# A change to a kernel

A Trainium2 kernel in Tile. Each change is traced through the code before it is run; then its result is given, and at the end why.

## The inputs

From the reference program:

~~~python
D_MODEL = 2048
BATCH = 1
SEQ = 256
DEPTH = 2
MEM_LEN = 256
N_HEADS = 12
MIX_WIDTH = 3 * D_MODEL // 4
HEAD_DIM = MIX_WIDTH // N_HEADS
DIFF_QK_DIM = HEAD_DIM // 2
N_KV_HEADS = 4
GQA_GROUP = N_HEADS // N_KV_HEADS
KV_WIDTH = N_KV_HEADS * HEAD_DIM
WINDOW = 128
BLOCK = 128
N_MEM_HEADS = 4
MEM_WIDTH = D_MODEL - MIX_WIDTH
MEM_HEAD_DIM = MEM_WIDTH // N_MEM_HEADS
D_FF = 4 * D_MODEL
N_BUCKETS = 32
MAX_DISTANCE = 128
RMS_EPS = 1e-6
NEG_INF = -1e30
N_LAYERS_A = (DEPTH + 1) // 2
N_LAYERS_B = DEPTH // 2
IN_A = 3 * MIX_WIDTH + MEM_WIDTH
IN_B = MIX_WIDTH + 2 * KV_WIDTH + MEM_WIDTH
kernel_name = "hybrid_diffattn_swa_sink_memxattn_encoder"
_drawn_inputs = setup_inputs
def setup_inputs(seed: int = 0) -> dict:
    key = jax.random.key(seed)
    ks = jax.random.split(key, 26)
    f32 = jnp.float32
    def w(k, shape, fan_in):
        return jax.random.normal(k, shape, f32) * fan_in ** -0.5
    def gain(k, shape):
        return 1.0 + 0.05 * jax.random.normal(k, shape, f32)
    x = jax.random.normal(ks[0], (BATCH, SEQ, D_MODEL), f32)
    mem = jax.random.normal(ks[1], (BATCH, MEM_LEN, D_MODEL), f32)
    offset = jax.random.randint(ks[2], (BATCH, 1), 0, 1024, dtype=jnp.int32)
    positions = offset + jnp.arange(SEQ, dtype=jnp.int32)[None, :]
    return {
        "x": x,
        "mem": mem,
        "positions": positions,
        "rel_bias": 0.5 * jax.random.normal(ks[3], (N_BUCKETS, N_HEADS), f32),
        "norm_attn": gain(ks[4], (DEPTH, D_MODEL)),
        "norm_mem": gain(ks[5], (DEPTH, D_MODEL)),
        "norm_mlp": gain(ks[6], (DEPTH, D_MODEL)),
        "w_in_a": w(ks[7], (N_LAYERS_A, D_MODEL, IN_A), D_MODEL),
        "a_q_norm": gain(ks[8], (N_LAYERS_A, DIFF_QK_DIM)),
        "a_k_norm": gain(ks[9], (N_LAYERS_A, DIFF_QK_DIM)),
        "a_lambda_q1": 0.1 * jax.random.normal(ks[10], (N_LAYERS_A, DIFF_QK_DIM), f32),
        "a_lambda_k1": 0.1 * jax.random.normal(ks[11], (N_LAYERS_A, DIFF_QK_DIM), f32),
        "a_lambda_q2": 0.1 * jax.random.normal(ks[12], (N_LAYERS_A, DIFF_QK_DIM), f32),
        "a_lambda_k2": 0.1 * jax.random.normal(ks[13], (N_LAYERS_A, DIFF_QK_DIM), f32),
        "a_subln": gain(ks[14], (N_LAYERS_A, HEAD_DIM)),
        "w_in_b": w(ks[15], (N_LAYERS_B, D_MODEL, IN_B), D_MODEL),
        "b_q_norm": gain(ks[16], (N_LAYERS_B, HEAD_DIM)),
        "b_k_norm": gain(ks[17], (N_LAYERS_B, HEAD_DIM)),
        "b_sink": 0.5 * jax.random.normal(ks[18], (N_LAYERS_B, N_HEADS), f32),
        "w_mem_kv": w(ks[19], (DEPTH, D_MODEL, 2 * MEM_WIDTH), D_MODEL),
        "m_q_norm": gain(ks[20], (DEPTH, MEM_HEAD_DIM)),
        "m_k_norm": gain(ks[21], (DEPTH, MEM_HEAD_DIM)),
        "w_out": w(ks[22], (DEPTH, MIX_WIDTH + MEM_WIDTH, D_MODEL), MIX_WIDTH + MEM_WIDTH),
        "w_up": w(ks[23], (DEPTH, D_MODEL, D_FF), D_MODEL),
        "w_down": w(ks[24], (DEPTH, D_FF, D_MODEL), D_FF),
    }
def setup_inputs(seed=0):
    import zlib
    import numpy as np
    out = dict(_drawn_inputs(seed))
    spreads = {}
    factors = {'norm_mem': 8.0,
     'a_lambda_q1': 8.0,
     'b_q_norm': 8.0,
     'b_k_norm': 8.0,
     'b_sink': 8.0,
     'm_q_norm': 8.0,
     'm_k_norm': 8.0,
     'a_lambda_q2': 3.134}
    for name, (base, spread) in spreads.items():
        noise = np.random.default_rng([zlib.crc32(name.encode()), seed]).standard_normal(out[name].shape)
        drawn = base * np.exp(spread * noise) if base else spread * noise
        out[name] = __import__('jax').numpy.asarray(drawn.astype(out[name].dtype))
    for name, factor in factors.items():
        out[name] = (out[name] * factor).astype(out[name].dtype)
    return out
~~~

## The kernel

This version passes the check below.

~~~python
import math
from collections import deque
from contextlib import ExitStack
import numpy as np
import concourse.bacc as bacc
import concourse.bass as bass
import concourse.tile as tile
from concourse import mybir
from concourse._compat import with_exitstack
from concourse.bass_utils import run_bass_kernel_spmd
from concourse.masks import make_identity
F32 = mybir.dt.float32
F32R = mybir.dt.float32r
BF16 = mybir.dt.bfloat16
I32 = mybir.dt.int32
AF = mybir.ActivationFunctionType
ALU = mybir.AluOpType
AX = mybir.AxisListType
P = 128
S = 256
D = 2048
KT = D // P
FF = 4 * D
EPS = 1e-6
NEG = -1e30
LOWEST = -3.0e38
LAM_INIT = 0.8 - 0.6 * math.exp(-0.3 * 0)
G_ATTN, G_MEM, G_MLP = 0, 2 * KT, 4 * KT
G_AQ, G_AK, G_BQ, G_BK = 96, 97, 98, 99
G_MQ, G_MK, G_SUB = 100, 102, 104
NG = 105
R_SINK = 256
NR = 268
@with_exitstack
def trunk(ctx: ExitStack, tc: tile.TileContext, xin, memin, pos, rel, gcol, rows,
          w_a, w_b, w_mem, w_out, w_up, w_down, out):
    nc = tc.nc
    cp = ctx.enter_context(tc.tile_pool(name="cp", bufs=1))
    wp = ctx.enter_context(tc.tile_pool(name="wp", bufs=4))
    xp = ctx.enter_context(tc.tile_pool(name="xp", bufs=1))
    tp = ctx.enter_context(tc.tile_pool(name="tp", bufs=1))
    pp = ctx.enter_context(tc.tile_pool(name="pp", bufs=4, space=bass.MemoryType.PSUM))
    dp = ctx.enter_context(tc.tile_pool(name="dp", bufs=1, space=bass.MemoryType.DRAM))
    uid = [0]
    def nm(s):
        uid[0] += 1
        return f"{s}{uid[0]}"
    def bank(tag="aux"):
        return pp.tile([P, 512], F32, tag=tag, name=nm(tag))
    def half(tag):
        return xp.tile([P, 2, 256], F32R, tag=tag, name=nm(tag), bufs=16 if tag == "x2" else 12)
    def blk(shape, dt):
        return xp.tile(shape, dt, tag="blk", name=nm("blk"), bufs=10)
    def big(shape):
        return xp.tile(shape, F32, tag="big", name=nm("big"), bufs=1)
    def t2k(shape, dt=F32):
        return tp.tile(shape, dt, tag="t2k", name=nm("t2k"), bufs=6)
    def t1k():
        return tp.tile([P, 256], F32, tag="t1k", name=nm("t1k"), bufs=4)
    def small(n):
        return tp.tile([P, n], F32, tag="sm", name=nm("sm"), bufs=24)
    def as32(t):
        return t.bitcast(F32)
    gc = cp.tile([P, NG], F32, name="gc")
    nc.sync.dma_start(gc, gcol)
    xT = cp.tile([P, KT, S], F32, name="xT")
    nc.scalar.preload_act_table_set("natural_log_exp_and_others")
    ident = cp.tile([P, P], F32, name="ident")
    make_identity(nc, ident)
    ones = cp.tile([P, P], F32, name="ones")
    nc.vector.memset(ones, 1.0)
    acc = cp.tile([P, S], F32, name="acc")
    r2 = cp.tile([P, S], F32, name="r2")
    gs = cp.tile([P, 5], F32, name="gs")
    neglam = cp.tile([P, 1], F32, name="neglam")
    rw = cp.tile([P, NR], F32, name="rw")
    def inv_sqrt(dst, src, n):
        y = small(n)
        nc.scalar.activation(y, src, AF.Ln)
        nc.scalar.activation(y, y, AF.Exp, scale=-0.5)
        e = small(n)
        nc.vector.tensor_tensor(e, y, y, op=ALU.mult)
        nc.vector.scalar_tensor_tensor(e, e, -0.5, src, op0=ALU.mult, op1=ALU.mult)
        nc.vector.scalar_tensor_tensor(dst, e, 1.5, y, op0=ALU.add, op1=ALU.mult)
    pending = deque()
    def tick(n=1):
        for _ in range(n if len(pending) < 24 else 2):
            if pending:
                pending.popleft()()
    def idle():
        pass
    def flush():
        while pending:
            pending.popleft()()
    def piece(src, parts=1):
        raw = wp.tile([P, 1024], F32, tag="raw", name=nm("raw"))
        hi = wp.tile([P, 1024], F32R, tag="hi", name=nm("hi"))
        lo = wp.tile([P, 1024], F32R, tag="lo", name=nm("lo"))
        n = 1024 // parts
        for i in range(parts):
            c = slice(i * n, (i + 1) * n)
            nc.sync.dma_start(raw[:, c], src[:, c])
            nc.scalar.copy(hi[:, c], raw[:, c])
            nc.vector.tensor_tensor(lo[:, c], raw[:, c], as32(hi)[:, c], op=ALU.subtract)
        return hi, lo
    def split_gain(hi, lo, src, g):
        nc.scalar.activation(hi, src, AF.Copy, scale=g)
        nc.vector.scalar_tensor_tensor(lo, src, g, as32(hi), op0=ALU.mult, op1=ALU.subtract)
    def split(hi, lo, src):
        nc.scalar.copy(hi, src)
        nc.vector.tensor_tensor(lo, src, as32(hi), op=ALU.subtract)
    def split_tok(hi, lo, src, g):
        split_gain(hi, lo, src, g)
    def make_x2(src, g, tag="x2"):
        t = half(tag)
        split_gain(t[:, 0, :], t[:, 1, :], src, g)
        return t
    def add_sq(k, src):
        if k == 0:
            nc.scalar.activation(acc, src, AF.Square)
        else:
            sq = t1k()
            nc.scalar.activation(sq, src, AF.Square)
            nc.gpsimd.tensor_tensor(acc, acc, sq, op=ALU.add)
    def tok_stats(st):
        ps = bank()
        for t in range(2):
            nc.tensor.matmul(ps[:, t:t + 1], lhsT=acc[:, t * P:(t + 1) * P], rhs=ones[:, 0:1], start=True, stop=True)
        e1 = small(2)
        nc.vector.tensor_scalar(e1, ps[:, 0:2], 1.0 / D, EPS, op0=ALU.mult, op1=ALU.add)
        nc.vector.tensor_scalar_mul(st[:, 0:2], e1, EPS)
        inv_sqrt(st[:, 2:4], e1, 2)
    def mlp_stats():
        ps = bank()
        nc.tensor.matmul(ps[:, 0:S], lhsT=ones, rhs=acc, start=True, stop=True)
        e1 = t1k()
        nc.vector.tensor_scalar(e1, ps[:, 0:S], 1.0 / D, EPS, op0=ALU.mult, op1=ALU.add)
        nc.vector.reciprocal(r2, e1)
    def chunk_tok(w, c, X2, before=None, parts=1):
        ps = [bank("mm") for _ in range(2)]
        for j in range(8):
            if before is not None:
                before(j)
            hi, lo = piece(w[c, j], parts if j < 2 else 1)
            for t in range(2):
                for kk in range(2):
                    k = 2 * j + kk
                    ws = slice(kk * 512, kk * 512 + 512)
                    xh = X2[k][:, 0, t * P:(t + 1) * P]
                    xl = X2[k][:, 1, t * P:(t + 1) * P]
                    nc.tensor.matmul(ps[t], lhsT=xh, rhs=hi[:, ws], start=(k == 0), stop=False)
                    nc.tensor.matmul(ps[t], lhsT=xl, rhs=hi[:, ws], start=False, stop=False)
                    nc.tensor.matmul(ps[t], lhsT=xh, rhs=lo[:, ws], start=False, stop=(k == KT - 1))
            tick()
        return ps
    def chunk_out(w, c, nj, x2_of, tag, steps=1, hold=0):
        ps = [bank(tag) for _ in range(4)]
        def mms(o, k, ws, hi, lo, x2):
            flat = x2.rearrange("p a s -> p (a s)")
            if k == 0:
                nc.tensor.matmul(ps[o], lhsT=hi[:, ws], rhs=flat, start=True, stop=False)
            nc.tensor.matmul(ps[o][:, 256:512], lhsT=lo[:, ws], rhs=x2[:, 0, :], start=False, stop=False)
            if k > 0:
                nc.tensor.matmul(ps[o], lhsT=hi[:, ws], rhs=flat, start=False, stop=(k == 2 * nj - 1))
        held = []
        for j in range(nj):
            hi, lo = piece(w[c, j])
            x2 = [x2_of(2 * j), x2_of(2 * j + 1)]
            if j >= nj - hold:
                held.append((j, hi, lo, x2))
                continue
            for kk in range(2):
                for o in range(4):
                    mms(o, 2 * j + kk, slice(kk * 512 + o * P, kk * 512 + (o + 1) * P), hi, lo, x2[kk])
            tick(steps)
        for o in range(4 if held else 0):
            for j, hi, lo, x2 in held:
                for kk in range(2):
                    mms(o, 2 * j + kk, slice(kk * 512 + o * P, kk * 512 + (o + 1) * P), hi, lo, x2[kk])
        return ps
    def norm_T(ps, st, nseg, g):
        dim = 512 // nseg
        qn = []
        ms = small(2 * nseg)
        rs = small(2 * nseg)
        for t in range(2):
            sq = t2k([P, 512])
            nc.scalar.activation(sq, ps[t], AF.Square)
            m = ms[:, t * nseg:(t + 1) * nseg]
            nc.vector.tensor_reduce(m, sq.rearrange("p (n d) -> p n d", d=dim), axis=AX.X, op=ALU.add)
            nc.vector.tensor_scalar(m, m, 1.0 / dim, st[:, t:t + 1], op0=ALU.mult, op1=ALU.add)
        inv_sqrt(rs, ms, 2 * nseg)
        for t in range(2):
            q = t2k([P, 512])
            nc.vector.tensor_tensor(q.rearrange("p (n d) -> p n d", d=dim), ps[t].rearrange("p (n d) -> p n d", d=dim),
                                    rs[:, t * nseg:(t + 1) * nseg].unsqueeze(2).broadcast_to([P, nseg, dim]), op=ALU.mult)
            qn.append(q)
        hi = blk([P, 4, S], F32R)
        lo = blk([P, 4, S], F32R)
        def tr(t):
            pt = bank()
            for h in range(4):
                nc.tensor.transpose(out=pt[:, h * P:(h + 1) * P], in_=qn[t][:, h * P:(h + 1) * P], identity=ident)
            v = pt.rearrange("p (h s) -> p h s", s=P)
            split_gain(hi[:, :, t * P:(t + 1) * P], lo[:, :, t * P:(t + 1) * P], v, g)
        pending.extendleft([lambda: tr(1), lambda: tr(0), idle])
        return hi, lo
    def val_f32(ps, st):
        v = blk([P, 2, 512], F32)
        for t in range(2):
            nc.scalar.activation(v[:, t, :], ps[t], AF.Copy, scale=st[:, 2 + t:3 + t])
        return v
    def val_split(ps, st):
        hi = blk([P, 2, 512], F32R)
        lo = blk([P, 2, 512], F32R)
        for t in range(2):
            split_tok(hi[:, t, :], lo[:, t, :], ps[t], st[:, 2 + t:3 + t])
        return hi, lo
    def transpose_p(p_of):
        pt = bank()
        for kt in range(2):
            for qt in range(2):
                nc.tensor.transpose(out=pt[:, kt * S + qt * P:kt * S + (qt + 1) * P], in_=p_of(qt)[:, kt * P:(kt + 1) * P], identity=ident)
        return pt
    def diff_head(hl, qT, kT, v, bias, H2, hg):
        box = {}
        def scores():
            box["s"] = []
            m = small(4)
            nm_ = small(4)
            sm = small(4)
            ps = [bank(), bank()]
            for qt in range(2):
                qs = slice(qt * P, (qt + 1) * P)
                for a, b in ((0, 0), (0, 1), (1, 0)):
                    for c in range(2):
                        r = slice(c * 64, c * 64 + 64)
                        nc.tensor.matmul(ps[c][:, qt * S:(qt + 1) * S], lhsT=qT[a][r, hl, qs], rhs=kT[b][r, hl, :],
                                         start=(a + b == 0), stop=(a == 1))
            for qt in range(2):
                s = t2k([P, 2, S])
                for c in range(2):
                    i = c * 2 + qt
                    nc.vector.tensor_tensor_reduce(s[:, c, :], ps[c][:, qt * S:(qt + 1) * S], bias[:, hg, qt, :], 1.0, LOWEST,
                                                   ALU.add, ALU.max, m[:, i:i + 1])
                    nc.vector.tensor_scalar_mul(nm_[:, i:i + 1], m[:, i:i + 1], -1.0)
                    nc.scalar.activation(s[:, c, :], s[:, c, :], AF.Exp, bias=nm_[:, i:i + 1], scale=1.0, accum_out=sm[:, i:i + 1])
                box["s"].append(s)
            box["sm"] = sm
        def values():
            sm = box["sm"]
            rec = small(2)
            nc.vector.reciprocal(rec, sm[:, 2:4])
            rho = small(2)
            nc.vector.scalar_tensor_tensor(rho, sm[:, 0:2], neglam[:, 0:1], rec, op0=ALU.mult, op1=ALU.mult)
            for qt in range(2):
                s = box["s"][qt]
                nc.vector.scalar_tensor_tensor(s[:, 0, :], s[:, 1, :], rho[:, qt:qt + 1], s[:, 0, :], op0=ALU.mult, op1=ALU.add)
            pt = transpose_p(lambda qt: box["s"][qt][:, 0, :])
            aT = t2k([P, 512])
            nc.scalar.copy(aT, pt)
            box["aT"] = aT
        def mix():
            sm = box["sm"]
            aT = box["aT"]
            po = bank()
            ss = small(2)
            for qt in range(2):
                o = po[:, qt * P:(qt + 1) * P]
                for kt in range(2):
                    nc.tensor.matmul(o, lhsT=aT[:, kt * S + qt * P:kt * S + (qt + 1) * P], rhs=v[:, kt, hl * P:(hl + 1) * P],
                                     start=(kt == 0), stop=(kt == 1))
                junk = t1k()
                nc.scalar.activation(junk[:, 0:P], o, AF.Square, accum_out=ss[:, qt:qt + 1])
            s2 = small(2)
            nc.vector.scalar_tensor_tensor(s2, sm[:, 0:2], EPS, sm[:, 0:2], op0=ALU.mult, op1=ALU.mult)
            nc.vector.scalar_tensor_tensor(ss, ss, 1.0 / P, s2, op0=ALU.mult, op1=ALU.add)
            rs = small(2)
            inv_sqrt(rs, ss, 2)
            on = t1k()
            nc.vector.tensor_tensor(on.rearrange("p (a e) -> p a e", e=P), po[:, 0:S].rearrange("p (a e) -> p a e", e=P),
                                    rs.unsqueeze(2).broadcast_to([P, 2, P]), op=ALU.mult)
            box["on"] = on
        def finish():
            pt = bank()
            for qt in range(2):
                nc.tensor.transpose(out=pt[:, qt * P:(qt + 1) * P], in_=box["on"][:, qt * P:(qt + 1) * P], identity=ident)
            t = half("h2")
            split_gain(t[:, 0, :], t[:, 1, :], pt[:, 0:S], gs[:, 4:5])
            H2[hg] = t
        return scores, values, mix, finish
    def plain_head(hl, kl, qT, kT, v, bias, sink, H2, hg, tag):
        box = {}
        def scores():
            ps = bank()
            for qt in range(2):
                qs = slice(qt * P, (qt + 1) * P)
                o = ps[:, qt * S:(qt + 1) * S]
                nc.tensor.matmul(o, lhsT=qT[0][:, hl, qs], rhs=kT[0][:, kl, :], start=True, stop=False)
                nc.tensor.matmul(o, lhsT=qT[0][:, hl, qs], rhs=kT[1][:, kl, :], start=False, stop=False)
                nc.tensor.matmul(o, lhsT=qT[1][:, hl, qs], rhs=kT[0][:, kl, :], start=False, stop=True)
            s = t2k([P, 2, S])
            nmx = small(2)
            sm = small(2)
            if bias is not None:
                m = small(2)
                for qt in range(2):
                    nc.vector.tensor_tensor_reduce(s[:, qt, :], ps[:, qt * S:(qt + 1) * S], bias[:, hg, qt, :], 1.0, LOWEST,
                                                   ALU.add, ALU.max, m[:, qt:qt + 1])
                nc.vector.tensor_scalar(nmx, m, sink, -1.0, op0=ALU.max, op1=ALU.mult)
                src = s
            else:
                src = ps.rearrange("p (a k) -> p a k", k=S)
                nc.vector.tensor_reduce(nmx, src, axis=AX.X, op=ALU.max, negate=True)
            for qt in range(2):
                nc.scalar.activation(s[:, qt, :], src[:, qt, :], AF.Exp, bias=nmx[:, qt:qt + 1], scale=1.0, accum_out=sm[:, qt:qt + 1])
            if sink is not None:
                es = small(2)
                nc.scalar.activation(es, nmx, AF.Exp, bias=sink, scale=1.0)
                nc.vector.tensor_tensor(sm, sm, es, op=ALU.add)
            rec = small(2)
            nc.vector.reciprocal(rec, sm)
            for qt in range(2):
                nc.vector.tensor_scalar_mul(s[:, qt, :], s[:, qt, :], rec[:, qt:qt + 1])
            box["s"] = s
        def values():
            pt = transpose_p(lambda qt: box["s"][:, qt, :])
            ah = t2k([P, 512], F32R)
            al = t2k([P, 512], F32R)
            split(ah, al, pt)
            box["a"] = (ah, al)
        def finish():
            ah, al = box["a"]
            po = bank()
            o = po[:, 0:S]
            es = slice(kl * P, (kl + 1) * P)
            for kt in range(2):
                ks = slice(kt * S, (kt + 1) * S)
                nc.tensor.matmul(o, lhsT=v[0][:, kt, es], rhs=ah[:, ks], start=(kt == 0), stop=False)
                nc.tensor.matmul(o, lhsT=v[0][:, kt, es], rhs=al[:, ks], start=False, stop=False)
                nc.tensor.matmul(o, lhsT=v[1][:, kt, es], rhs=ah[:, ks], start=False, stop=(kt == 1))
            t = half(tag)
            split(t[:, 0, :], t[:, 1, :], o)
            H2[hg] = t
        return scores, values, finish
    def pipeline(heads):
        n = len(heads)
        ns = len(heads[0])
        for i in range(n + ns - 1):
            for s in range(ns):
                h = i - s
                if 0 <= h < n:
                    pending.append(heads[h][s])
    bkt = dp.tile([4, 64 * S], BF16, name="bkt")
    bsv = dp.tile([P, 12 * 2 * S], F32, name="bsv")
    tabs = {}
    def bias_buckets0():
        pq = t1k().bitcast(I32)
        nc.sync.dma_start(pq, pos.rearrange("(a s) -> a s", a=1).broadcast_to([P, S]))
        pk = small(2).bitcast(I32)
        nc.sync.dma_start(pk, pos.rearrange("(t p) -> p t", p=P))
        dl = t2k([P, 2, S], I32)
        for t in range(2):
            nc.gpsimd.tensor_tensor(dl[:, t, :], pk[:, t:t + 1].broadcast_to([P, S]), pq, op=ALU.subtract)
        f = t2k([P, 2, S])
        nc.vector.tensor_copy(f, dl)
        n = t2k([P, 2, S])
        tabs["fn"] = (f, n)
        nc.vector.scalar_tensor_tensor(n, f, -1.0, f, op0=ALU.mult, op1=ALU.max)
    def bias_buckets1():
        f, n = tabs["fn"]
        b = t2k([P, 2, S])
        tabs["b"] = b
        nc.vector.tensor_scalar_min(b, n, 8.0)
        for thr in (12, 16, 23, 32):
            nc.vector.scalar_tensor_tensor(b, n, float(thr), b, op0=ALU.is_ge, op1=ALU.add)
    def bias_buckets2():
        f, n = tabs["fn"]
        b = tabs["b"]
        for thr in (46, 64, 91):
            nc.vector.scalar_tensor_tensor(b, n, float(thr), b, op0=ALU.is_ge, op1=ALU.add)
        nc.vector.tensor_scalar(f, f, 0.0, 16.0, op0=ALU.is_gt, op1=ALU.mult)
        bb = t1k().bitcast(BF16).rearrange("p (t k) -> p t k", k=S)
        nc.vector.tensor_tensor(bb, b, f, op=ALU.add)
        nc.sync.dma_start(bkt.rearrange("(t g) (r k) -> (g r) t k", t=2, k=S), bb)
    def bias_table():
        tab = cp.tile([P, 48], F32, name="tab")
        nc.vector.memset(tab, 0.0)
        for g in range(4):
            nc.sync.dma_start(tab[32 * g:32 * g + 32, 12 * g:12 * g + 12], rel)
        parts = []
        for i in range(3):
            part = cp.tile([P, 48], BF16, name=f"tab{i}")
            nc.vector.tensor_copy(part, tab)
            if i < 2:
                nc.vector.tensor_tensor(tab, tab, part, op=ALU.subtract)
            parts.append(part)
        it = cp.tile([P, 1], I32, name="iti")
        for g in range(4):
            nc.gpsimd.iota(it[32 * g:32 * g + 32, :], pattern=[[0, 1]], base=0, channel_multiplier=1)
        itf = cp.tile([P, 1], F32, name="itf")
        nc.vector.tensor_copy(itf, it)
        tabs["parts"], tabs["iota"] = parts, itf
    def bias_hot(i):
        bc = blk([P, 2048], BF16)
        for g in range(4):
            nc.sync.dma_start(bc[32 * g:32 * g + 32, :], bkt[g:g + 1, i * 2048:i * 2048 + 2048].broadcast_to([32, 2048]))
        oh = blk([P, 8, S], BF16)
        nc.vector.tensor_scalar(oh.rearrange("p r q -> p (r q)"), bc, tabs["iota"][:, 0:1], None, op0=ALU.is_equal)
        tabs[i] = oh
    def bias_rows(i, bias):
        oh = tabs[i]
        for qt in range(2):
            ps = bank()
            for r in range(8):
                for n, part in enumerate(tabs["parts"]):
                    nc.tensor.matmul(ps[:, r * 48:(r + 1) * 48], lhsT=oh[:, r, qt * P:(qt + 1) * P], rhs=part, start=(n == 0), stop=(n == 2))
            (nc.scalar.copy if qt else nc.vector.tensor_copy)(
                bias[:, :, qt, :].rearrange("p h (g r) -> p h g r", r=64)[:, :, :, 8 * i:8 * i + 8],
                ps[:, 0:384].rearrange("p (r g h) -> p h g r", g=4, h=12))
    def bias_save(bias):
        nc.sync.dma_start(bsv, bias.rearrange("p h t k -> p (h t k)"))
    def bias_load():
        bias = big([P, 12, 2, S])
        nc.sync.dma_start(bias.rearrange("p h t k -> p (h t k)"), bsv)
        a = bias[:, :, 0, P:S]
        nc.gpsimd.affine_select(out=a, in_=a, pattern=[[0, 12], [-1, P]], compare_op=ALU.is_ge, fill=NEG, base=0, channel_multiplier=1)
        b = bias[:, :, 1, 0:P]
        nc.gpsimd.affine_select(out=b, in_=b, pattern=[[0, 12], [1, P]], compare_op=ALU.is_ge, fill=NEG, base=0, channel_multiplier=-1)
        return bias
    def scalars():
        nc.sync.dma_start(rw, rows.broadcast_to([P, NR]))
        lv = rw[:, 0:256].rearrange("p (a b d) -> p a b d", a=2, b=2)
        pr = t1k()[:, 0:128].rearrange("p (a d) -> p a d", a=2)
        nc.vector.tensor_tensor(pr, lv[:, :, 0, :], lv[:, :, 1, :], op=ALU.mult)
        lm = small(2)
        nc.vector.tensor_reduce(lm, pr, axis=AX.X, op=ALU.add)
        le = small(2)
        nc.scalar.activation(le, lm, AF.Exp)
        nc.vector.tensor_tensor(neglam, le[:, 1:2], le[:, 0:1], op=ALU.subtract)
        nc.vector.tensor_scalar_add(neglam, neglam, -LAM_INIT)
        nc.vector.tensor_scalar_mul(gs[:, 0:1], gc[:, G_AQ:G_AQ + 1], 64 ** -0.5)
        nc.vector.tensor_scalar_mul(gs[:, 1:2], gc[:, G_BQ:G_BQ + 1], 128 ** -0.5)
        nc.vector.tensor_scalar_mul(gs[:, 2:4], gc[:, G_MQ:G_MQ + 2], 128 ** -0.5)
        nc.vector.tensor_scalar_mul(gs[:, 4:5], gc[:, G_SUB:G_SUB + 1], 1.0 - LAM_INIT)
    mst = cp.tile([P, 4], F32, name="mst")
    def mem_part(layer, qm, H2):
        M2 = [None] * KT
        box = {}
        def before(j):
            if j % 2 == 0:
                raw = wp.tile([P, 4, S], F32, tag="raw", name=nm("raw"))
                nc.sync.dma_start(raw, memin[:, 512 * j:512 * j + 1024].rearrange("p (k s) -> p k s", s=S))
                box["raw"] = raw
            for k in (2 * j, 2 * j + 1):
                src = box["raw"][:, k % 4, :]
                M2[k] = make_x2(src, gc[:, G_MEM + layer * KT + k:G_MEM + layer * KT + k + 1])
                if layer == 0:
                    add_sq(k, src)
        ps = chunk_tok(w_mem[layer], 0, M2, before)
        if layer == 0:
            tok_stats(mst)
        kT = norm_T(ps, mst, 4, gc[:, G_MK + layer:G_MK + layer + 1])
        vbox = [None, None]
        heads = [plain_head(h, h, qm, kT, vbox, None, None, H2, 12 + h, "x2") for h in range(4)]
        for h in range(4):
            pending.append(heads[h][0])
        ps = chunk_tok(w_mem[layer], 1, M2)
        flush()
        vbox[0], vbox[1] = val_split(ps, mst)
        pipeline([h[1:] for h in heads])
    def out_proj(layer, H2):
        X2 = [None] * KT
        for c in range(4):
            ps = chunk_out(w_out[layer], c, 8, lambda k: H2[k], "mm" if c % 2 == 0 else "aux", 2)
            for o in range(4):
                d = 4 * c + o
                t = t1k()
                nc.vector.tensor_tensor(t, ps[o][:, 256:512], xT[:, d, :], op=ALU.add)
                nc.vector.tensor_tensor(xT[:, d, :], ps[o][:, 0:256], t, op=ALU.add)
                X2[d] = make_x2(xT[:, d, :], gc[:, G_MLP + layer * KT + d:G_MLP + layer * KT + d + 1])
                add_sq(d, xT[:, d, :])
        return X2
    def mlp(layer, X2, last):
        hT = []
        wide = big([P, 6, 4, S])
        for c in range(16):
            ps = chunk_out(w_up[layer], c, 8, lambda k: X2[k], "mm" if c % 2 == 0 else "aux")
            if c == 0:
                mlp_stats()
            ht = wide[:, c] if c < 6 else blk([P, 4, S], F32)
            for o in range(4):
                t = t1k()
                nc.scalar.copy(t, ps[o][:, 256:512])
                nc.vector.tensor_tensor(t, ps[o][:, 0:256], t, op=ALU.add)
                nc.vector.scalar_tensor_tensor(ht[:, o, :], t, 0.0, t, op0=ALU.max, op1=ALU.mult)
            hT.append(ht)
        N2 = [None] * KT
        def h2_of(k):
            t = half("h2")
            split(t[:, 0, :], t[:, 1, :], hT[k // 4][:, k % 4, :])
            return t
        for c in range(4):
            ps = chunk_out(w_down[layer], c, 32, h2_of, "mm" if c % 2 == 0 else "aux", hold=2 if last and c == 3 else 0)
            for o in range(4):
                d = 4 * c + o
                t = t1k()
                nc.scalar.copy(t, ps[o][:, 256:512])
                nc.vector.tensor_tensor(t, ps[o][:, 0:256], t, op=ALU.add)
                nc.vector.tensor_tensor(t, t, r2, op=ALU.mult)
                nc.vector.tensor_tensor(xT[:, d, :], xT[:, d, :], t, op=ALU.add)
                if last:
                    nc.sync.dma_start(out[:, d * S:(d + 1) * S], xT[:, d, :])
                else:
                    N2[d] = make_x2(xT[:, d, :], gc[:, G_ATTN + KT + d:G_ATTN + KT + d + 1])
                    add_sq(d, xT[:, d, :])
        return N2
    X2 = [None] * KT
    st0 = cp.tile([P, 4], F32, name="st0")
    def first(j):
        nc.sync.dma_start(xT[:, 2 * j:2 * j + 2, :], xin[:, 512 * j:512 * j + 512].rearrange("p (k s) -> p k s", s=S))
        for k in (2 * j, 2 * j + 1):
            X2[k] = make_x2(xT[:, k, :], gc[:, G_ATTN + k:G_ATTN + k + 1])
            if k > 1:
                add_sq(k - 2, xT[:, k - 2, :])
    bias = big([P, 12, 2, S])
    pending.extend([idle] * 5 + [scalars, bias_buckets0, bias_buckets1, bias_buckets2, bias_table])
    for i in range(9):
        if i < 8:
            pending.append(lambda i=i: bias_hot(i))
        if i > 0:
            pending.append(lambda i=i: bias_rows(i - 1, bias))
    pending.append(lambda: bias_save(bias))
    H2 = [None] * KT
    for g in range(3):
        ps = chunk_tok(w_a, 6 + g, X2, first if g == 0 else None, 2 if g == 0 else 1)
        if g == 0:
            for k in (KT - 2, KT - 1):
                add_sq(k, xT[:, k, :])
            tok_stats(st0)
        v = val_f32(ps, st0)
        ps = chunk_tok(w_a, g, X2)
        qT = norm_T(ps, st0, 8, gs[:, 0:1])
        ps = chunk_tok(w_a, 3 + g, X2)
        kT = norm_T(ps, st0, 8, gc[:, G_AK:G_AK + 1])
        pipeline([diff_head(h, qT, kT, v, bias, H2, 4 * g + h) for h in range(4)])
    ps = chunk_tok(w_a, 9, X2)
    qm = norm_T(ps, st0, 4, gs[:, 2:3])
    mem_part(0, qm, H2)
    X2 = out_proj(0, H2)
    flush()
    X2 = mlp(0, X2, False)
    st1 = cp.tile([P, 4], F32, name="st1")
    H2 = [None] * KT
    bias = bias_load()
    ps = chunk_tok(w_b, 3, X2)
    tok_stats(st1)
    kT = norm_T(ps, st1, 4, gc[:, G_BK:G_BK + 1])
    ps = chunk_tok(w_b, 4, X2)
    vv = val_split(ps, st1)
    for g in range(3):
        ps = chunk_tok(w_b, g, X2)
        qT = norm_T(ps, st1, 4, gs[:, 1:2])
        pipeline([plain_head(h, (4 * g + h) // 3, qT, kT, vv, bias, rw[:, R_SINK + 4 * g + h:R_SINK + 4 * g + h + 1], H2, 4 * g + h, "h2")
                  for h in range(4)])
    ps = chunk_tok(w_b, 5, X2)
    qm = norm_T(ps, st1, 4, gs[:, 3:4])
    mem_part(1, qm, H2)
    X2 = out_proj(1, H2)
    flush()
    mlp(1, X2, True)
def _pieces(w):
    n, k, m = w.shape
    return np.ascontiguousarray(
        w.reshape(n, k // 256, 2, P, m // 512, 512).transpose(0, 4, 1, 3, 2, 5)).reshape(n, m // 512, k // 256, P, 1024)
def _cols(v):
    n, d = v.shape
    return v.reshape(n * (d // P), P).T
def _feature_major(x):
    return np.ascontiguousarray(x.reshape(S, KT, P).transpose(2, 1, 0)).reshape(P, KT * S)
def kernel(**inputs):
    a = {k: np.asarray(v) for k, v in inputs.items()}
    two = lambda v: np.concatenate([v, v], axis=1).T
    gcol = np.concatenate(
        [_cols(a["norm_attn"]), _cols(a["norm_mem"]), _cols(a["norm_mlp"]), two(a["a_q_norm"]), two(a["a_k_norm"]),
         a["b_q_norm"].T, a["b_k_norm"].T, a["m_q_norm"].T, a["m_k_norm"].T, a["a_subln"].T], axis=1)
    rows = np.concatenate([a["a_lambda_q1"], a["a_lambda_k1"], a["a_lambda_q2"], a["a_lambda_k2"], a["b_sink"]], axis=1)
    arrays = {
        "xin": _feature_major(a["x"][0]),
        "memin": _feature_major(a["mem"][0]),
        "pos": a["positions"].reshape(S),
        "rel": a["rel_bias"],
        "gcol": gcol,
        "rows": rows,
        "w_a": _pieces(a["w_in_a"])[0],
        "w_b": _pieces(a["w_in_b"])[0],
        "w_mem": _pieces(a["w_mem_kv"]),
        "w_out": _pieces(a["w_out"]),
        "w_up": _pieces(a["w_up"]),
        "w_down": _pieces(a["w_down"]),
    }
    nc = bacc.Bacc("TRN2", target_bir_lowering=False, num_devices=1)
    feed, args = {}, []
    for name, v in arrays.items():
        v = np.ascontiguousarray(v)
        feed[f"in_{name}"] = v
        args.append(nc.dram_tensor(f"in_{name}", v.shape, mybir.dt.from_np(v.dtype), kind="ExternalInput").ap())
    out = nc.dram_tensor("out", (P, KT * S), F32, kind="ExternalOutput").ap()
    with tile.TileContext(nc) as tc:
        trunk(tc, *args, out)
    r = run_bass_kernel_spmd(nc, [feed], core_ids=[0])
    y = np.asarray(r.results[0]["out"]).reshape(P, KT, S)
    return np.ascontiguousarray(y.transpose(2, 1, 0)).reshape(1, S, D)
~~~

## The check

Each version is built for the chip and then run in the instruction-level simulator with its race detector on. The run must end, and the outputs must be finite and agree with the reference within bounds. A version can fail by a data race, a semaphore race, a deadlock, NaN or inf, wrong values, a read of memory that it has not written, or a refusal by the build. The simulator fills memory that was never written with NaN and refuses most reads of bytes that still belong to an earlier tile. Tile gives a tile its slot at its first write; tiles of one tag take their slots in the order in which the code first writes them, while other ready work may be reordered; a deadlock over slots is found when the kernel is built.

## Change 1, to the kernel above

~~~diff
--- before.py
+++ after.py
@@ -24,6 +24,8 @@
 EPS = 1e-6
 NEG = -1e30
 LOWEST = -3.0e38
+GAP = 5
+WAIT = 2
 LAM_INIT = 0.8 - 0.6 * math.exp(-0.3 * 0)
 G_ATTN, G_MEM, G_MLP = 0, 2 * KT, 4 * KT
 G_AQ, G_AK, G_BQ, G_BK = 96, 97, 98, 99
@@ -82,16 +84,31 @@
         nc.vector.tensor_tensor(e, y, y, op=ALU.mult)
         nc.vector.scalar_tensor_tensor(e, e, -0.5, src, op0=ALU.mult, op1=ALU.mult)
         nc.vector.scalar_tensor_tensor(dst, e, 1.5, y, op0=ALU.add, op1=ALU.mult)
-    pending = deque()
+    tasks = []
+    clock = [0]
+    class Task:
+        def __init__(self, stages, after=(), wait=0):
+            self.stages = deque(stages)
+            self.after = list(after)
+            self.ready = clock[0] + wait
+            tasks.append(self)
+        def can(self):
+            return all(not t.stages for t in self.after)
+        def step(self):
+            self.stages.popleft()()
+            self.ready = clock[0] + GAP
+            if not self.stages:
+                tasks.remove(self)
     def tick(n=1):
-        for _ in range(n if len(pending) < 24 else 2):
-            if pending:
-                pending.popleft()()
-    def idle():
-        pass
+        clock[0] += 1
+        for _ in range(n):
+            for t in tasks:
+                if t.ready <= clock[0] and t.can():
+                    t.step()
+                    break
     def flush():
-        while pending:
-            pending.popleft()()
+        while tasks:
+            next(t for t in tasks if t.can()).step()
     def piece(src, parts=1):
         raw = wp.tile([P, 1024], F32, tag="raw", name=nm("raw"))
         hi = wp.tile([P, 1024], F32R, tag="hi", name=nm("hi"))
@@ -203,8 +220,8 @@
                 nc.tensor.transpose(out=pt[:, h * P:(h + 1) * P], in_=qn[t][:, h * P:(h + 1) * P], identity=ident)
             v = pt.rearrange("p (h s) -> p h s", s=P)
             split_gain(hi[:, :, t * P:(t + 1) * P], lo[:, :, t * P:(t + 1) * P], v, g)
-        pending.extendleft([lambda: tr(1), lambda: tr(0), idle])
-        return hi, lo
+        task = Task([lambda: (tr(0), tr(1))], wait=WAIT)
+        return (hi, lo), task
     def val_f32(ps, st):
         v = blk([P, 2, 512], F32)
         for t in range(2):
@@ -343,14 +360,6 @@
             split(t[:, 0, :], t[:, 1, :], o)
             H2[hg] = t
         return scores, values, finish
-    def pipeline(heads):
-        n = len(heads)
-        ns = len(heads[0])
-        for i in range(n + ns - 1):
-            for s in range(ns):
-                h = i - s
-                if 0 <= h < n:
-                    pending.append(heads[h][s])
     bkt = dp.tile([4, 64 * S], BF16, name="bkt")
     bsv = dp.tile([P, 12 * 2 * S], F32, name="bsv")
     tabs = {}
@@ -402,11 +411,10 @@
         nc.vector.tensor_copy(itf, it)
         tabs["parts"], tabs["iota"] = parts, itf
     def bias_hot(i):
-        bc = blk([P, 2048], BF16)
-        for g in range(4):
-            nc.sync.dma_start(bc[32 * g:32 * g + 32, :], bkt[g:g + 1, i * 2048:i * 2048 + 2048].broadcast_to([32, 2048]))
         oh = blk([P, 8, S], BF16)
-        nc.vector.tensor_scalar(oh.rearrange("p r q -> p (r q)"), bc, tabs["iota"][:, 0:1], None, op0=ALU.is_equal)
+        hot = oh.rearrange("p r q -> p (r q)")
+        nc.sync.dma_start(hot, bkt[:, i * 2048:(i + 1) * 2048].unsqueeze(1).broadcast_to([4, 32, 2048]))
+        nc.vector.tensor_scalar(hot, hot, tabs["iota"][:, 0:1], None, op0=ALU.is_equal)
         tabs[i] = oh
     def bias_rows(i, bias):
         oh = tabs[i]
@@ -444,7 +452,7 @@
         nc.vector.tensor_scalar_mul(gs[:, 2:4], gc[:, G_MQ:G_MQ + 2], 128 ** -0.5)
         nc.vector.tensor_scalar_mul(gs[:, 4:5], gc[:, G_SUB:G_SUB + 1], 1.0 - LAM_INIT)
     mst = cp.tile([P, 4], F32, name="mst")
-    def mem_part(layer, qm, H2):
+    def mem_part(layer, qm, qd, H2):
         M2 = [None] * KT
         box = {}
         def before(j):
@@ -455,20 +463,22 @@
             for k in (2 * j, 2 * j + 1):
                 src = box["raw"][:, k % 4, :]
                 M2[k] = make_x2(src, gc[:, G_MEM + layer * KT + k:G_MEM + layer * KT + k + 1])
-                if layer == 0:
-                    add_sq(k, src)
+            if layer == 0 and j % 2 == 0:
+                for k in range(2 * j, 2 * j + 4):
+                    add_sq(k, box["raw"][:, k % 4, :])
+            if layer == 0 and j == 7:
+                tok_stats(mst)
         ps = chunk_tok(w_mem[layer], 0, M2, before)
-        if layer == 0:
-            tok_stats(mst)
-        kT = norm_T(ps, mst, 4, gc[:, G_MK + layer:G_MK + layer + 1])
+        kT, kd = norm_T(ps, mst, 4, gc[:, G_MK + layer:G_MK + layer + 1])
         vbox = [None, None]
         heads = [plain_head(h, h, qm, kT, vbox, None, None, H2, 12 + h, "x2") for h in range(4)]
-        for h in range(4):
-            pending.append(heads[h][0])
+        for h in heads:
+            Task(h[:1], (qd, kd))
         ps = chunk_tok(w_mem[layer], 1, M2)
         flush()
         vbox[0], vbox[1] = val_split(ps, mst)
-        pipeline([h[1:] for h in heads])
+        for h in heads:
+            Task(h[1:])
     def out_proj(layer, H2):
         X2 = [None] * KT
         for c in range(4):
@@ -524,13 +534,10 @@
             if k > 1:
                 add_sq(k - 2, xT[:, k - 2, :])
     bias = big([P, 12, 2, S])
-    pending.extend([idle] * 5 + [scalars, bias_buckets0, bias_buckets1, bias_buckets2, bias_table])
-    for i in range(9):
-        if i < 8:
-            pending.append(lambda i=i: bias_hot(i))
-        if i > 0:
-            pending.append(lambda i=i: bias_rows(i - 1, bias))
-    pending.append(lambda: bias_save(bias))
+    for f in (scalars, bias_buckets0, bias_buckets1, bias_buckets2, bias_table):
+        prep = Task([f], tasks[-1:], wait=5)
+    rows_done = [Task([lambda i=i: bias_hot(i), lambda i=i: bias_rows(i, bias)], [prep], wait=11) for i in range(8)]
+    Task([lambda: bias_save(bias)], rows_done)
     H2 = [None] * KT
     for g in range(3):
         ps = chunk_tok(w_a, 6 + g, X2, first if g == 0 else None, 2 if g == 0 else 1)
@@ -540,13 +547,14 @@
             tok_stats(st0)
         v = val_f32(ps, st0)
         ps = chunk_tok(w_a, g, X2)
-        qT = norm_T(ps, st0, 8, gs[:, 0:1])
+        qT, qd = norm_T(ps, st0, 8, gs[:, 0:1])
         ps = chunk_tok(w_a, 3 + g, X2)
-        kT = norm_T(ps, st0, 8, gc[:, G_AK:G_AK + 1])
-        pipeline([diff_head(h, qT, kT, v, bias, H2, 4 * g + h) for h in range(4)])
+        kT, kd = norm_T(ps, st0, 8, gc[:, G_AK:G_AK + 1])
+        for h in range(4):
+            Task(diff_head(h, qT, kT, v, bias, H2, 4 * g + h), [qd, kd] + rows_done)
     ps = chunk_tok(w_a, 9, X2)
-    qm = norm_T(ps, st0, 4, gs[:, 2:3])
-    mem_part(0, qm, H2)
+    qm, qd = norm_T(ps, st0, 4, gs[:, 2:3])
+    mem_part(0, qm, qd, H2)
     X2 = out_proj(0, H2)
     flush()
     X2 = mlp(0, X2, False)
@@ -555,17 +563,18 @@
     bias = bias_load()
     ps = chunk_tok(w_b, 3, X2)
     tok_stats(st1)
-    kT = norm_T(ps, st1, 4, gc[:, G_BK:G_BK + 1])
+    kT, kd = norm_T(ps, st1, 4, gc[:, G_BK:G_BK + 1])
     ps = chunk_tok(w_b, 4, X2)
     vv = val_split(ps, st1)
     for g in range(3):
         ps = chunk_tok(w_b, g, X2)
-        qT = norm_T(ps, st1, 4, gs[:, 1:2])
-        pipeline([plain_head(h, (4 * g + h) // 3, qT, kT, vv, bias, rw[:, R_SINK + 4 * g + h:R_SINK + 4 * g + h + 1], H2, 4 * g + h, "h2")
-                  for h in range(4)])
+        qT, qd = norm_T(ps, st1, 4, gs[:, 1:2])
+        for h in range(4):
+            n = 4 * g + h
+            Task(plain_head(h, n // 3, qT, kT, vv, bias, rw[:, R_SINK + n:R_SINK + n + 1], H2, n, "h2"), [qd, kd])
     ps = chunk_tok(w_b, 5, X2)
-    qm = norm_T(ps, st1, 4, gs[:, 3:4])
-    mem_part(1, qm, H2)
+    qm, qd = norm_T(ps, st1, 4, gs[:, 3:4])
+    mem_part(1, qm, qd, H2)
     X2 = out_proj(1, H2)
     flush()
     mlp(1, X2, True)
~~~

### Trace

1. The diff, hunk by hunk.
 - Constants `GAP = 5`, `WAIT = 2`.
 - `pending` becomes `tasks` plus `clock`. `tick` runs the first task in list order that is ready and whose `after` tasks are finished. `flush` ignores times.
 - `norm_T`: both transposes become one task with wait 2, and a handle is returned. It touches tag "aux" and two "blk" tiles.
 - `pipeline` is removed.
 - `bias_hot`: one DMA goes straight into `oh`, compared in place. It uses one "blk" instead of two.
 - `mem_part`: `add_sq` runs in groups of four, `tok_stats(mst)` moves into `before(7)`, and heads become tasks.
 - Bias preparation becomes a chain of tasks, eight two-stage tasks and a save task.
 - Layer A heads become four-stage tasks after `[qd, kd] + rows_done`. Layer B heads become three-stage tasks after `[qd, kd]`.

2. Clock of the preparation. Each prep task has `ready` 5 and the previous task in `after` (`tasks[-1:]` is evaluated before the new task is appended). Tick 5 runs `scalars`, 6, 7 and 8 the buckets, 9 `bias_table`. The hot tasks are ready at 11, so ticks 11 to 15 run hot 0 to 4. At 16 task 0 is ready again (11+5) and first in the list: rows 0. Ticks 17 to 20 run rows 1 to 4, and 21 to 23 hot 5 to 7. Hot i precedes rows i in every case, and `tabs["iota"]` is written at 9. Every name has a writer before its reader.

3. "blk" slots (10). Is there an overflow around this time? `v` is written after tick 8, hot 0 to 4 by tick 15, hot 5 to 7 at 21 to 23, and qT `hi`, `lo` later. Rows 0 to 4 come before hot 5 and need no new "blk", so at most `v`, three hots and qT are held, with kT next: 8 tiles. It fits.

4. `bias_hot` operands. The source is `bkt[:, 2048 columns].unsqueeze(1).broadcast_to([4, 32, 2048])`, the destination `[128, 2048]`. Partition 32g+b gets row g, as the four old DMAs gave. The element count agrees (262144), and only the source repeats. Whether the builder accepts a 3-D source beside a 2-D destination cannot be read from the printed lines; it stays a small risk. The in-place `is_equal` reads and writes the same bytes at the same positions. Bucket ids up to 31 are exact in bf16.

5. Clock of group 0 in layer A. The chunks take ticks 1-8, 9-16 and 17-24. `qd` is created at clock 16 with `ready` 18, but bias tasks stand before it in the list through tick 23, so it runs at 24. `kd` is created at 24, ready 26. The four heads are created at 24, ready 24. Hot 5 to 7 left `ready` at 26, 27 and 28, so 26 to 28 run rows 5 to 7. Tick 29 runs `bias_save`, and 30 runs `kd`. All dependencies are then finished.

6. The heads. Tick 31: head 0 `scores`, whose `ready` becomes 36. Tick 32: head 1 `scores`. `val_f32` for group 1 comes between and takes only "blk". Tick 33: head 0 is not ready, head 1 neither, so head 2 `scores`. Tick 34: head 3 `scores`. Tick 35: nothing. Tick 36: head 0 `values`. The code order is S0 S1 S2 S3 V0 V1 V2 V3. The removed `pipeline` gave S0, S1, V0, S2, V1, M0 and so on.

7. "t2k" has `bufs=6`. Does this order fit? Each `scores` does `s = t2k([P, 2, S])` once per `qt`, two tiles a head, both kept in `box["s"]`. Heads 0, 1 and 2 take all six slots. Head 3's first `s` is the seventh. Tiles of `norm_T` and the buckets came earlier and can be released by work already written. The seventh slot needs the release of head 0's `s`, whose last readers are the transposes in head 0's `values`, written later in the code.

8. Can head 0's `values` run ahead? Ready work of other kinds may be reordered, and its banks do not stop it: head 3's score matmuls take only "aux" banks, whose earlier readers are the reductions of heads 1 and 2. Its first lines are `rec = small(2)`, `nc.vector.reciprocal(rec, sm[:, 2:4])`, then `rho`. Both are tag "sm". Tiles of one tag are first written in code order. Head 3's `m` is also tag "sm", and its first write is the accumulator output `m[:, i:i + 1]` of the very `tensor_tensor_reduce` that first writes head 3's `s[:, c, :]`. `m` therefore cannot be written before the seventh "t2k" slot exists, and `rec` cannot be written before `m`.

9. Does a free "sm" slot help? There are 24 slots and the four heads' scores name 12, so space is not the obstacle; the order of first writes is. The release of head 0's `s` also cannot skip `rho`: the transposes read `box["s"][qt][:, 0, :]`, which the line using `rho[:, qt:qt + 1]` has to write first.

10. The cycle: head 3 reduction → slot of head 0's `s` → head 0 transposes → `rho` → `rec` → first write of head 3's `m` → head 3 reduction. It closes with no dependence on timing, since ticks are counted while the kernel is being written out.

11. Remaining places. In `mem_part`, `add_sq` for k = 2j..2j+3 reads the same `raw` loaded at even j, all 16 k are covered by j = 6, and `tok_stats(mst)` at j = 7 follows them. `mst` is ready before `norm_T`. Plain heads take one `s` each: for the memory heads four scores take four slots, then `ah` and `al` make six, and head 1's `ah` waits only for head 0's transposes, whose "sm" tiles were already written. The memory heads' `vbox` is filled after `flush()` and before the later stages are queued. `flush()` before each `mlp` empties the tasks, so ten "blk" tiles are free there.

12. Weighing: the slot cycle in layer A group 0 is fixed by the tick count and found at build. The DMA shape in `bias_hot` is the only rival and looks acceptable. The forecast is a deadlock over "t2k" and "sm" slots.

Verdict before the run: it deadlocks (chance of passing: 10 in 100).

### Result

The version deadlocked.

~~~text
DeadlockException: Deadlock detected!
Tile t2k235_1525 (needed by I-1526, InstCustomDveAnt from kernel.py::261) is waiting for a slot of tag 't2k' of pool 'tp' (bufs=6); all of that tag's slots are held by t2k202_1373, t2k203_1380, t2k212_1422, t2k213_1429, t2k225_1476, t2k226_1483.
Tile mm361_2015 (needed by I-2023, InstMatmult from kernel.py::168) is waiting for a slot of tag 'mm' of pool 'pp' (bufs=4); all of that tag's slots are held by mm215_1439, mm216_1440, mm281_1722, mm282_1723.
Tile hi394_2172 (needed by I-2175, InstTensorCopy from kernel.py::120) is waiting for a slot of tag 'hi' of pool 'wp' (bufs=4); all of that tag's slots are held by hi364_2018, hi369_2042, hi374_2074, hi384_2123.
Tile raw426_2323 (needed by I-2326, InstDMACopy from kernel.py::119) is waiting for a slot of tag 'raw' of pool 'wp' (bufs=4); all of that tag's slots are held by raw393_2171, raw403_2220, raw413_2269, raw416_2287.
If the tiles on a line above must be live at the same time, raise bufs= for their tag or give some of them another tag.
  line 618, in kernel: with tile.TileContext(nc) as tc:
~~~

## Trying a fix

Steps 6 to 10 already found it: `t2k235_1525` is head 3's first `s` at line 261, behind the six held tiles of heads 0 to 2; the mm, hi and raw waits follow. `GAP = 5` admits four heads; a limit of two, `norm_T` and the memory tails included, is tried.

~~~diff
--- before.py
+++ after.py
@@ -25,5 +25,5 @@
 NEG = -1e30
 LOWEST = -3.0e38
-GAP = 5
+GAP = 2
 WAIT = 2
 LAM_INIT = 0.8 - 0.6 * math.exp(-0.3 * 0)
@@ -222,4 +222,5 @@
             split_gain(hi[:, :, t * P:(t + 1) * P], lo[:, :, t * P:(t + 1) * P], v, g)
         task = Task([lambda: (tr(0), tr(1))], wait=WAIT)
+        tasks.insert(0, tasks.pop())
         return (hi, lo), task
     def val_f32(ps, st):
@@ -478,6 +479,7 @@
         flush()
         vbox[0], vbox[1] = val_split(ps, mst)
+        tails = []
         for h in heads:
-            Task(h[1:])
+            tails.append(Task(h[1:], tails[-2:-1]))
     def out_proj(layer, H2):
         X2 = [None] * KT
~~~

With gap 2 and one task per tick, a third head cannot start: heads hold at most four "t2k" tiles, and one `norm_T`, now first in the list, adds two, making six. The memory tails finish by the sixth tick of `out_proj`, before `H2[12]` is read. The main risk is "blk" in layer B, counted at exactly ten when the memory keys are transposed; a missed reader there could deadlock again. That count leaves no margin but holds. Chance of passing: 87 in 100.

The patched version passed the check.

The run confirms that the deadlock is gone with all hunks together; the patched version was not run on a chip. The patch cures the fault. Three heads of layer A just fill the six slots and would fit alone; the limit of two leaves the two slots that a `norm_T` written among them needs. For the memory heads "at most four" is false: two memory tails can hold four tiles beside two waiting `s`. The gap of five is given up. Putting `norm_T` first and chaining the tails add order that no run tested alone.

## Why change 1 failed

By the stated rule, tiles of one tag are first written in code order. A stage that releases another tag's slot therefore cannot run ahead if the release depends on the first write of a tile that stands, in its own tag's order, behind one that the blocked instruction keeps from being written, however many slots are free. Before the change, `pipeline` protected these lines: it wrote S2 only after V0, so the small tiles of a releasing `values` preceded those of the next `scores`.

On a chip. The build stops while the instructions are being ordered, so no program exists and nothing reaches a chip.

The trace in hindsight. The forecast was right, by the right cause. Steps 5 to 10 decided it, and the printed names confirm the ticks: `t2k212`, `t2k213`, then `mm215`, `mm216`, then `t2k225` match S1 at tick 32, the next chunk's banks, and S2 at tick 33. Three numbers for the piece and five for head 3's small tiles and banks lead from `t2k226` to `t2k235`.

Step 3's eight is an upper bound: in written order the hot tiles are read by tick 28 and kT comes at 30. The doubt of step 4 over the DMA shape is settled for the check: the patched version keeps that `bias_hot` and passed. Step 11 followed the plain heads only as far as head 1's `ah`. Their order under a gap of five was never reached by a run that passed, and the patched version chains the memory tails.

To carry over. When a scheduler of tasks replaces a fixed interleaving, write out the order of first writes for several heads and count tiles kept between stages against `bufs`. Then check whether the release depends on the first write of a tile that stands, in its tag's order, behind one that the blocked instruction keeps from being written.
